# A change to a kernel

A Trainium2 kernel in raw Bass. Each change is traced through the code before it is run; then its result is given, and at the end why.

## The inputs

From the reference program:

~~~python
D_MODEL = 1024
BATCH = 1
SEQ = 256
DEPTH = 2
CTX_LEN = 256
GRID_W = 64
N_MIXERS = 2
N_HGRN = (DEPTH + 1) // 2
N_MAMBA = DEPTH // 2
EPS = 1e-6
HG_HEADS = 8
HG_KDIM = 128
HG_VDIM = D_MODEL // HG_HEADS
HG_KEY = HG_HEADS * HG_KDIM
HG_CHUNK = 16
HG_IN = 3 * HG_KEY + 2 * D_MODEL
HG_SPLITS = [HG_KEY, HG_KEY + D_MODEL, 2 * HG_KEY + D_MODEL, 3 * HG_KEY + D_MODEL]
MB_EXPAND = 2
MB_INNER = MB_EXPAND * D_MODEL
MB_HEADDIM = 64
MB_HEADS = MB_INNER // MB_HEADDIM
MB_GROUPS = 8
MB_HPG = MB_HEADS // MB_GROUPS
MB_STATE = 128
MB_GN = MB_GROUPS * MB_STATE
MB_CONV = 3
MB_CONV_CH = MB_INNER + 2 * MB_GN
MB_CHUNK = 64
MB_IN = MB_INNER + MB_CONV_CH + 2 * MB_HEADS
D_FF = 2816
kernel_name = 'hybrid_hgrn2_mamba2_prefix_dit'
_drawn_inputs = setup_inputs
def setup_inputs(seed: int = 0) -> dict:
    key = jax.random.key(seed)
    ks = jax.random.split(key, 24)
    nrm = lambda k, shape, s: jax.random.normal(k, shape, jnp.float32) * s
    D = D_MODEL
    dt0 = jnp.exp(jax.random.uniform(ks[15], (N_MAMBA, 2, MB_HEADS), jnp.float32)
                  * (math.log(0.1) - math.log(0.001)) + math.log(0.001))
    return {
        'x': nrm(ks[0], (BATCH, SEQ, D), 1.0),
        'c': nrm(ks[1], (BATCH, D), 1.0),
        'ctx': nrm(ks[2], (BATCH, CTX_LEN, D), 1.0),
        'c_ctx': nrm(ks[3], (D,), 1.0),
        'ada_w': nrm(ks[4], (DEPTH, D, 6 * D), D ** -0.5),
        'ada_b': nrm(ks[5], (DEPTH, 6 * D), 0.02),
        'pre_norm': 1.0 + nrm(ks[6], (DEPTH, 2, D), 0.05),
        'post_norm': 1.0 + nrm(ks[7], (DEPTH, 2, D), 0.05),
        'hg_w_in': nrm(ks[8], (N_HGRN, D, HG_IN), D ** -0.5),
        'hg_w_out': nrm(ks[9], (N_HGRN, D, D), D ** -0.5),
        'hg_norm': 1.0 + nrm(ks[10], (N_HGRN, D), 0.05),
        'hg_lb_logits': nrm(ks[11], (2, N_HGRN + 1, HG_KEY), 0.5),
        'mb_w_in': nrm(ks[12], (N_MAMBA, D, MB_IN), D ** -0.5),
        'mb_conv_w': nrm(ks[13], (N_MAMBA, MB_CONV, MB_CONV_CH), MB_CONV ** -0.5),
        'mb_conv_b': nrm(ks[14], (N_MAMBA, MB_CONV_CH), 0.02),
        'mb_dt_bias': dt0 + jnp.log(-jnp.expm1(-dt0)),
        'mb_a_log': jnp.log(jax.random.uniform(ks[16], (N_MAMBA, 2, MB_HEADS), jnp.float32, 1.0, 16.0)),
        'mb_d': 1.0 + nrm(ks[17], (N_MAMBA, MB_HEADS), 0.1),
        'mb_norm': 1.0 + nrm(ks[18], (N_MAMBA, MB_INNER), 0.05),
        'mb_w_out': nrm(ks[19], (N_MAMBA, MB_INNER, D), MB_INNER ** -0.5),
        'ffn_w_up': nrm(ks[20], (DEPTH, D, 2 * D_FF), D ** -0.5),
        'ffn_conv_w': nrm(ks[21], (DEPTH, 3, 3, D_FF), 1.0 / 3.0),
        'ffn_conv_b': nrm(ks[22], (DEPTH, D_FF), 0.02),
        'ffn_w_down': nrm(ks[23], (DEPTH, D_FF, D), D_FF ** -0.5),
    }
def setup_inputs(seed=0):
    import zlib
    import numpy as np
    out = dict(_drawn_inputs(seed))
    spreads = {}
    factors = {'mb_conv_b': 6.017, 'mb_d': 19.395, 'ffn_conv_b': 5.205}
    for name, (base, spread) in spreads.items():
        noise = np.random.default_rng([zlib.crc32(name.encode()), seed]).standard_normal(out[name].shape)
        drawn = base * np.exp(spread * noise) if base else spread * noise
        out[name] = jnp.asarray(drawn.astype(out[name].dtype))
    for name, factor in factors.items():
        out[name] = (out[name] * factor).astype(out[name].dtype)
    return out
~~~

## The kernel

This version passes the check below. Parts that the changes do not touch are left out, as marked.

~~~python
from contextlib import ExitStack
import concourse.bass as bass
from concourse import mybir
F32 = mybir.dt.float32
F32R = mybir.dt.float32r
U32 = mybir.dt.uint32
ALU = mybir.AluOpType
ACT = mybir.ActivationFunctionType
P = 128
D = 1024
SEQ = 256
T = 2 * SEQ
KT = D // P
# ... lines 14 to 26 left out
CLAMP = 2.0 ** 62
class Steps:
    def __init__(self, eng, sem):
        self.eng, self.sem, self.n = eng, sem, 0
# ... lines 31 to 34 left out
    def wait(self, n=None):
        self.eng.wait_ge(self.sem, self.n if n is None else n)
class PsumPlan:
# ... lines 38 to 40 left out
        self.total, self.count = 0, {e: 0 for e in freed}
        self.filled, self.read = 0, {e: 0 for e in freed}
    def add(self, key, bank, by):
        self.prev[key] = self.last.get(bank)
        self.total += 1
        self.index[key] = (self.total, bank)
        self.count[by] += 1
        self.by[key] = (by, self.count[by])
        self.last[bank] = key
    def loop(self, fills, reads):
        before = (self.total, dict(self.count))
# ... lines 52 to 59 left out
    def done(self, ins, key):
        self.filled += 1
        assert self.index[key][0] == self.filled, key
        ins.then_inc(self.ready, 1)
    def empty(self, ins, by, key):
        self.read[by] += 1
        assert self.by[key] == (by, self.read[by]), key
        ins.then_inc(self.freed[by], 1)
    def wait_emptied(self, eng, key):
        by, n = self.by[key]
        eng.wait_ge(self.freed[by], n)
    def bank(self, key):
        return self.index[key][1]
    def wait_free(self, pe, key):
        if self.prev[key] is not None:
            by, n = self.by[self.prev[key]]
            pe.wait_ge(self.freed[by], n)
    def wait_ready(self, eng, key):
        eng.wait_ge(self.ready, self.index[key][0])
# ... lines 79 to 83 left out
    at, out = 0, {}
# ... lines 85 to 88 left out
PROWS, NPROWS = rows(("c", 8), ("c_ctx", 8), ("ada_b", 96), ("pre", 32), ("post", 32), ("hg_norm", 8),
                     ("lb", 32), ("mb_cw", 96), ("mb_cb", 32), ("mb_norm", 16), ("ff_cb", 44), ("ff_cw", 396))
PSLOTS = -(-NPROWS // P)
def program(nc, a, out):
    ctx = ExitStack()
    sems = {}
    def sem(name):
        if name not in sems:
            sems[name] = ctx.enter_context(nc.semaphore(name))
        return sems[name]
    def sb(stack, name, shape, dt=F32):
        return stack.enter_context(nc.sbuf_tensor(name, shape, dt))
    xT = sb(ctx, "xT", [P, KT, T])
# ... lines 102 to 107 left out
    pv = sb(ctx, "pv", [P, NPROWS])
    mod = sb(ctx, "mod", [P, 2, 48, 2])
    nsc = sb(ctx, "nsc", [P, 2, 2, KT, 2])
    gsc = sb(ctx, "gsc", [P, 2, 2, KT, 2])
    ident = sb(ctx, "ident", [P, P])
    ones = sb(ctx, "ones", [P, P])
    eps = sb(ctx, "eps", [P, 1])
    sq = sb(ctx, "sq", [P, 2, T])
    tmp = sb(ctx, "tmp", [P, 2, T])
    rstd = sb(ctx, "rstd", [P, T])
    mbs = sb(ctx, "mbs", [64, 3])
    bank = [ctx.enter_context(nc.psum_tensor(f"bank{i}", [P, 512], F32)) for i in range(8)]
# ... lines 120 to 126 left out
    rows_out = sb(ff, "rows_out", [P, 2, D])
    ff.close()
    hg = ExitStack()
    araw = sb(hg, "araw", [P, 2, 4, 512])
    scc = sb(hg, "scc", [P, KT, 32])
# ... lines 132 to 141 stand in the diff
    kx2 = [sb(hg, f"kx2{d}", [P, 4, 2 * CH]) for d in range(2)]
    qx2 = [sb(hg, f"qx2{d}", [P, 4, 2 * CH]) for d in range(2)]
    gs = sb(hg, "gs", [P, 3, T])
    vtok = sb(hg, "vtok", [P, 2, 4, P])
    st = [sb(hg, f"st{d}", [P, 3, P]) for d in range(2)]
    ket = [sb(hg, f"ket{d}", [P, 4, P]) for d in range(2)]
    attm = [sb(hg, f"attm{d}", [P, 4, P]) for d in range(2)]
    mask = sb(hg, "mask", [P, 2, P], U32)
    lb = sb(hg, "lb", [P, 2, KT])
    omlb = sb(hg, "omlb", [P, 2, 2, KT])
    lbt = sb(hg, "lbt", [P, 3, 2, KT])
    keep = sb(hg, "keep", [P, NCH + 1, CH])
    keep4 = sb(hg, "keep4", [P, NCH + 1])
# ... lines 155 to 183 left out
    wd = [[sb(mb, f"wd{d}{i}", [P, 2, 2, P]) for i in range(2)] for d in range(2)]
    ysum = sb(mb, "ysum", [P, 2, T])
    yg = sb(mb, "yg", [P, T])
# ... lines 187 to 192 stand in the diff
    plan = PsumPlan(psum_ready, {"act": sem("psum_freed_by_act"), "dve": sem("psum_freed_by_dve")})
    ADA_FIRST = 4
# ... lines 195 to 209 stand in the diff
        ring["g"] += 1
    def skey(key, by):
        plan.add(key, 4 + ring["s"] % 3, by)
        ring["s"] += 1
    TILES = ([2, 3, 0, 1], [3, 2, 1, 0])
    def ada_key(h, slot):
        if h < HEADS:
            if 1 <= slot <= ada_of[h]:
                skey(("at", ada_start[h] + slot - 1), "dve")
            if slot < ada_of[h]:
                plan.add(("am", ada_start[h] + slot), 3, "act")
    for h in range(HEADS + 2):
        p = h - 1
        G, S = h < HEADS, 0 <= p < HEADS
# ... lines 224 to 256 left out
        for half in range(2):
# ... lines 258 to 274 left out
        G, S, Q = g < GROUPS, 0 <= p < GROUPS, q >= 0
# ... lines 276 to 314 left out
    for half in range(2):
        for t in range(2):
            plan.add(("out", t, half), 2 * t + half, ("act", "dve")[half])
    subs, done_at, lo_of, at = [], [], [], {}
    lo_count = {"dve": 0, "pool": 0}
    def sub(key, n, c, src, done, by="dve"):
        at[key] = len(subs)
# ... lines 322 to 335 left out
    def plan_ffn_subs(l):
        for half in range(2):
# ... lines 338 to 342 left out
            for m in range(KT):
                done = plan.index[("fy", l, m)][0] if half else ffp[l, 0, "down"][0] + m + 1
# ... lines 345 to 362 left out
    w_landed = [sem(f"w_landed{i}") for i in range(SLOTS)]
    w_hi = sem("w_hi")
    w_lo = {"dve": sem("w_lo_dve"), "pool": sem("w_lo_pool")}
# ... lines 366 to 377 stand in the diff
    hf_ready, hh_ready, hl_ready = sem("hf_ready"), sem("hh_ready"), sem("hl_ready")
    yl_ready, odd_ready = sem("yl_ready"), sem("odd_ready")
    q_ready = sem("q_ready")
# ... lines 381 to 414 left out
    pdma = []
    for name, src in pgroups:
        r, n, done = PROWS[name], src.shape[0], 0
        while done < n:
# ... lines 419 to 424 stand in the diff
    block = ctx.enter_context(nc.Block())
    @block.sync
    def _(sp):
        def load_params():
            for slot, r, k, src in pdma:
                sp.dma_start(prow[r:r + k, slot, :], src).then_inc(p_landed, 16)
            for i, name in enumerate(("mb_dt_bias", "mb_a_log")):
                sp.dma_start(mbs[:, i:i + 1], a[name].rearrange("l d (h o) -> (l d h) o", o=1)).then_inc(mbs_landed, 16)
            for d in range(2):
                sp.dma_start(mbs[32 * d:32 * d + 32, 2:3], a["mb_d"].rearrange("l (h o) -> (l h) o", o=1)).then_inc(mbs_landed, 16)
        def load(n):
            size, c, src = subs[n]
            if n >= SLOTS:
# ... lines 438 to 459 stand in the diff
                if 1 <= n <= ada_of[h]:
                    load_ada(ada_start[h] + n - 1)
        for n in range(5 * HEADS + SLOTS, len(subs)):
            load(n)
        for t in range(2):
            sp.wait_ge(rows_act, t + 1)
            sp.wait_ge(rows_dve, t + 1)
            sp.dma_start(out[0, t * P:(t + 1) * P, :], rows_out[:, t, :]).then_inc(stored, 16)
        sp.wait_ge(stored, 32)
    @block.gpsimd
    def _(pool):
        step = Steps(pool, pool_step)
# ... lines 472 to 480 left out
        step.wait()
# ... lines 482 to 485 left out
        step(pool.affine_select(out=maskf[:, 0, :], in_=maskf[:, 0, :], compare_op=ALU.is_ge, fill=0.0, base=0,
                                pattern=[[1, P]], channel_multiplier=-1))
        step(pool.affine_select(out=maskf[:, 1, :], in_=maskf[:, 1, :], compare_op=ALU.is_ge, fill=0.0, base=0,
                                pattern=[[-1, P]], channel_multiplier=1))
        step.wait()
        pool.tensor_copy(mask[:, :, :], maskf[:, :, :]).then_inc(consts, 1)
# ... lines 492 to 525 left out
        def y_low(n, ks):
            for k in ks:
                pool.wait_ge(hh_ready, (2 * n + 1) * KT + n * KT + k + 1)
# ... lines 529 to 535 stand in the diff
        def scale_odd(n, w):
            pool.wait_ge(rstd_ready, 2 * n + 2)
            for m in range(1, KT, 2):
                if m >= 2:
                    pool.wait_ge(x_new, KT * n + m - 1)
                pool.tensor_tensor(tmp[:, 1, 0:w], yT[:, m, 0:w], rstd[:, 0:w], ALU.mult).then_inc(odd_ready, 1)
# ... lines 542 to 550 left out
        step.wait()
# ... lines 552 to 557 left out
        for g in range(MB_GROUPS):
# ... lines 559 to 569 left out
            for d in range(2):
                r = slice(32 * d + 4 * g, 32 * d + 4 * g + 4)
                pool.tensor_tensor(hd(dx[d][:, :, :], 2), hd(xtok[:, 0:2, :], 2),
                                   dtk[:, 0:2, r].unsqueeze(3).to_broadcast([P, 2, 4, HD]), ALU.mult).then_inc(scaled_ready, 1)
# ... lines 574 to 583 left out
    def _(act):
        step = Steps(act, act_step)
        sqx, sqy = [0], [0]
        def split_hi(n, i=0, per=0):
            size = subs[n][0]
            act.wait_ge(w_landed[n % SLOTS], i * 16 + 16 * (n // SLOTS + 1))
            if n >= SLOTS:
                act.wait_ge(psum_ready, i * per + done_at[n - SLOTS])
            act.activation(wh[:, n % SLOTS, 0:size], wraw[:, n % SLOTS, 0:size], ACT.Copy).then_inc(w_hi, 1)
        def square(m, src, n, y=False):
            if m >= 2:
                user, norms = (sq_added, sqy) if y else (sq_used, sqx)
                act.wait_ge(user, norms[0] * (KT - 2 if y else KT - 1) + m - 1)
            act.activation(sq[:, m % 2, 0:n], src, ACT.Square).then_inc(sq_ready, 1)
            if m == KT - 1:
                (sqy if y else sqx)[0] += 1
        def squares(n=T):
            for m in range(KT):
                xs[0] += 1
                act.wait_ge(x_new, xs[0])
                square(m, xT[:, m, 0:n], n)
        xs, hf = [0], [0]
        def rsqrt(key, n, dim, dst=None, signal=None):
            dst = rstd if dst is None else dst
            plan.wait_ready(act, key)
            ins = act.activation(dst[:, 0:n], bank[plan.bank(key)][:, 0:n], ACT.Ln, scale=1.0 / dim, bias=eps[:, 0:1])
# ... lines 610 to 617 stand in the diff
        def ada_rows(n):
            key = ("am", n)
            plan.wait_ready(act, key)
            plan.empty(act.activation(asum[:, :], bank[plan.bank(key)][:, :], ACT.Copy), "act", key)
        def ada_slot(h, slot):
            if slot < ada_of[h]:
                ada_rows(ada_start[h] + slot)
# ... lines 625 to 628 left out
        act.dma_start(xrow[:, 0:2, :], a["x"][0].rearrange("(t p) c -> p t c", p=P)).then_inc(x_landed, 16)
        act.dma_start(xrow[:, 2:4, :], a["ctx"][0].rearrange("(t p) c -> p t c", p=P)).then_inc(x_landed, 16)
        exp_ln_tables()
        plan.wait_emptied(act, ("pv", 0))
        cc = pv[:, 0:16].rearrange("p (b k) -> p k b", b=2)
        act.activation(scc[:, :, 0:2], cc, ACT.Exp, scale=-1.0).then_inc(silu_c, 1)
        act.wait_ge(silu_c, 2)
# ... lines 636 to 658 stand in the diff
                act.wait_ge(oms_ready, r)
            act.activation(sq[:, 0, :], bank[7][:, :], ACT.Square).then_inc(osq_ready, 1)
        def head_rsqrt(r):
# ... lines 662 to 665 left out
            step.wait()
            act.activation(osm[:, 1, :], osm[:, 1, :], ACT.Exp, scale=-0.5).then_inc(or_ready, 1)
        def gate_exps(h, d):
# ... lines 669 to 683 left out
            step.wait()
# ... lines 685 to 702 left out
        def value_rows(h):
            key = ("vt", h)
            plan.wait_ready(act, key)
            src = bank[plan.bank(key)][:, :].rearrange("p (t v) -> p t v", t=4)
# ... lines 707 to 710 left out
        def ke_rows(h, d):
# ... lines 712 to 714 left out
            src = bank[plan.bank(("ke", h, d))][:, :].rearrange("p (t k) -> p t k", t=4)
            plan.empty(act.activation(ket[d][:, :, :], src, ACT.Copy), "act", ("ke", h, d))
        def y_high(ks, key):
            for k in ks:
                plan.wait_emptied(act, (key, k))
                act.activation(hh[:, k, :], yT[:, k, :], ACT.Copy).then_inc(hh_ready, 1)
        for h in range(HEADS):
# ... lines 722 to 739 left out
            step.wait()
# ... lines 741 to 771 left out
        def ffn_act(l, n, next_subs):
            silu_table()
            for half in range(2):
# ... lines 775 to 780 left out
                def tile(i, c, first=False):
# ... lines 782 to 786 left out
                    act.activation(conv[:, u, 0:n], bank[2 * u][:, 0:n], ACT.Identity,
                                   scale=pv[:, bass.ds(i * 2 + (cw + c), 1)],
                                   bias=pv[:, bass.ds(i * 2 + (cb + c), 1)]).then_inc(conv_start, 1)
# ... lines 790 to 796 left out
                def high(i, c):
                    act.wait_ge(psum_freed_dve, i * 4 + (v0 + 2 * c + 2))
                    act.activation(fh[:, bass.ds(i * 2 + c, 1), 0:n], prod[:, c % 2, 0:n].unsqueeze(1), ACT.Copy).then_inc(fh_ready, 1)
# ... lines 800 to 844 left out
        def centre(g, i, key, dst, n, tile):
            plan.wait_ready(act, key)
            act.activation(dst, bank[plan.bank(key)][:, 0:n], ACT.Identity, scale=prm("mb_cw", 32 + tile),
                           bias=prm("mb_cb", tile)).then_inc(centre_ready, 1)
# ... lines 849 to 866 left out
        for g in range(MB_GROUPS + 2):
# ... lines 868 to 898 left out
            if Q:
                act.wait_ge(yg_ready, q + 1)
                act.activation(sq[:, 0, :], yg[:, :], ACT.Square).then_inc(ygsq_ready, 1)
# ... lines 902 to 909 left out
            if Q:
                act.wait_ge(ygms_ready, q + 1)
                step(act.activation(msq[:, 1, :], msq[:, 0, :], ACT.Ln, scale=1.0 / 256, bias=eps[:, 0:1]))
                step.wait()
# ... lines 914 to 919 left out
            if S:
                for d in range(2):
# ... lines 922 to 925 left out
                    act.activation(hs[:, d, :], bank[plan.bank(key)][:, 0:256], ACT.Copy).then_inc(hs_ready, 1)
# ... lines 927 to 940 left out
            if G:
                silu_table()
                for key, dst in ((("xs", g, 0), xf[:, 0, :]), (("xs", g, 1), xf[:, 1, :]), (("b", g), bf[:, g % 2, :]),
                                 (("c", g), cf[:, g % 2, :])):
                    plan.wait_emptied(act, key)
                    act.activation(dst, dst, ACT.Silu).then_inc(conv_silu, 1)
# ... lines 947 to 968 left out
        for t in range(2):
            key = ("out", t, 0)
            plan.wait_ready(act, key)
            act.activation(rows_out[:, t, 0:512], bank[plan.bank(key)][:, :], ACT.Copy).then_inc(rows_act, 1)
    @block.vector
    def _(dve):
        step = Steps(dve, dve_step)
        V = dve
        def split_lo(n, i=0, lo=0, hi=None):
            size = subs[n][0]
            hi = size if hi is None else hi
            if lo == 0:
                dve.wait_ge(w_hi, i * 4 + (n + 1))
            s = n % SLOTS
            ins = dve.tensor_tensor(wl[:, s, lo:hi], wraw[:, s, lo:hi], wh[:, s, lo:hi].bitcast(F32), ALU.subtract)
            if hi == size:
                ins.then_inc(w_lo["dve"], 1)
        def ada_add(n):
            key = ("at", n)
            plan.wait_ready(dve, key)
            src = bank[plan.bank(key)][:, :].rearrange("p (c j b) -> p c j b", c=4, j=4)[:, :, :, 0:2]
            step.wait()
# ... lines 991 to 1007 stand in the diff
        def residual(l, s, n=T):
            rn[0] += 1
            dve.wait_ge(rstd_ready, rn[0])
            x0 = xn[0]
            step.wait()
            turned = {}
            for m in range(KT + 1):
                if m < KT and m % 2 == 0:
                    if m >= 2:
                        dve.wait_ge(x_new, x0 + m - 1)
                    turned[m] = step(V.tensor_tensor(tmp[:, m % 2, 0:n], yT[:, m, 0:n], rstd[:, 0:n], ALU.mult))
                if m >= 1:
# ... lines 1020 to 1023 left out
                    else:
                        step.wait(turned[k])
                    for b in range(n // SEQ):
                        r = slice(b * SEQ, (b + 1) * SEQ)
                        ins = V.scalar_tensor_tensor(out=xT[:, k, r], in0=tmp[:, k % 2, r], scalar=gsc[:, l, s, k, b:b + 1],
                                                     in1=xT[:, k, r], op0=ALU.mult, op1=ALU.add)
# ... lines 1030 to 1042 stand in the diff
                    step(V.tensor_tensor(t[:, 0:n], xT[:, m, 0:n], rstd[:, 0:n], ALU.mult))
                    step.wait()
                    for b in range(n // SEQ):
                        r = slice(b * SEQ, (b + 1) * SEQ)
# ... lines 1047 to 1079 stand in the diff
        step(V.reciprocal(lbt[:, 1, :, :], lbt[:, 1, :, :]))
        step.wait()
        step(V.tensor_tensor(lb[:, :, :], lbt[:, 0, :, :], lbt[:, 1, :, :], ALU.mult))
# ... lines 1083 to 1097 stand in the diff
            kv = bank[plan.bank(key)]
            if h >= 1:
                dve.wait_ge(inter_done, 2 * (h - 1) + d + 1)
            step(V.tensor_copy(st[d][:, 0, :], kv[:, 0:P]))
            for j in range(1, 3):
                end = 4 * TILES[d][j] + (3 if d == 0 else 0)
                step.wait()
# ... lines 1105 to 1108 left out
            plan.empty(ins, "dve", key)
# ... lines 1110 to 1124 left out
        def head_norm(r):
            dve.wait_ge(or_ready, r + 1)
            V.tensor_tensor(tmp[:, 0, :].rearrange("p (t v) -> p t v", t=4),
                            bank[7][:, :].rearrange("p (t v) -> p t v", t=4),
                            osm[:, 1, :].unsqueeze(2).to_broadcast([P, 4, P]), ALU.mult).then_inc(on_ready, 1)
# ... lines 1130 to 1135 left out
        def gate_products(h, d):
# ... lines 1137 to 1141 left out
            V.tensor_scalar(A[:, :], A[:, :], CLAMP, None, ALU.min).then_inc(e_clamped, 1)
# ... lines 1143 to 1162 left out
            step.wait()
# ... lines 1164 to 1167 left out
            V.tensor_tensor(ch(B), ch(C), ch(C)[:, :, mid:mid + 1].to_broadcast([P, NCH, CH]), ALU.subtract).then_inc(d_ready, 1)
            step.wait(small)
# ... lines 1170 to 1174 left out
            step.wait()
# ... lines 1176 to 1181 left out
            step.wait()
# ... lines 1183 to 1195 left out
            step.wait()
# ... lines 1197 to 1205 left out
            V.tensor_tensor(ch(B), ch(A), s[:, 2, :].unsqueeze(2).to_broadcast([P, NCH, CH]), ALU.mult).then_inc(qk_ready, 1)
            V.tensor_tensor(ch(Dd), ch(C), s[:, 1, :].unsqueeze(2).to_broadcast([P, NCH, CH]), ALU.mult).then_inc(qin_ready, 1)
        for h in range(HEADS):
# ... lines 1209 to 1218 left out
            V.tensor_scalar(g, g, CLAMP, None, ALU.min).then_inc(eg_clamped, 1)
# ... lines 1220 to 1344 left out
        def dt_rates():
# ... lines 1346 to 1354 left out
            step.wait()
# ... lines 1356 to 1358 left out
            step.wait()
            step(V.scalar_tensor_tensor(out=dtf[:, :], in0=u, scalar=0.0, in1=w, op0=ALU.max, op1=ALU.add))
            step.wait()
            step(V.tensor_scalar(e, dtf[:, :], acol[:, 0:1], -1.0, ALU.mult, ALU.mult))
            step.wait()
# ... lines 1364 to 1379 left out
            step.wait()
# ... lines 1381 to 1400 left out
        def conv_taps(g, i, key, dst, n, tile):
# ... lines 1402 to 1406 left out
            step.wait()
# ... lines 1408 to 1426 left out
        for g in range(MB_GROUPS + 2):
# ... lines 1428 to 1470 left out
            if Q:
                dve.wait_ge(ygr_ready, q + 1)
                V.tensor_tensor(yg[:, :].rearrange("p (t c) -> p t c", t=2), yg[:, :].rearrange("p (t c) -> p t c", t=2),
                                msq[:, 1, :].unsqueeze(2).to_broadcast([P, 2, 256]), ALU.mult).then_inc(yn_ready, 1)
# ... lines 1475 to 1479 left out
            if S:
                for d in range(2):
# ... lines 1482 to 1486 left out
                    step.wait()
# ... lines 1488 to 1495 left out
            if S:
# ... lines 1497 to 1507 left out
                step.wait()
# ... lines 1509 to 1530 left out
    def _(pe):
        def gemm(dst, w, hi, lo, nk, k0=0, need=None):
            skip = dict(skip_group_check=True) if k0 else {}
            for k in range(k0, nk):
                if need is not None:
                    need(k)
                W, L = w(wh, k), w(wl, k)
                pe.matmul(dst, W, hi(k), start=(k == 0), stop=False, **skip)
# ... lines 1539 to 1547 stand in the diff
                        continue
                    W, L = w(wh, k), w(wl, k)
                    pe.matmul(dst, W, hi(k), start=(k == 0), stop=False, skip_group_check=True)
                    pe.matmul(dst, W, lo(k), start=False, stop=False, skip_group_check=True)
                    ins = pe.matmul(dst, L, hi(k), start=False, stop=(k == KT - 1), skip_group_check=True)
                    if k == KT - 1:
                        finish(ins)
# ... lines 1555 to 1558 left out
        def tile_w(n, c=P):
            return lambda w, k: w[:, (n + k * c // SUB) % SLOTS, k * c % SUB:k * c % SUB + c]
        def project(key, n=T, k0=0):
# ... lines 1562 to 1564 left out
            plan.done(gemm(bank[plan.bank(key)][:, 0:n], tile_w(at[key]), hi, lo, KT, k0), key)
        def square_sum(key, n=T):
            plan.wait_free(pe, key)
            for m in range(KT):
                sqm[0] += 1
                pe.wait_ge(sq_ready, sqm[0])
                ins = pe.matmul(bank[7][:, 0:n], ones[:, :], sq[:, m % 2, 0:n], start=(m == 0), stop=(m == KT - 1))
                if m < KT - 1:
                    ins.then_inc(sq_used, 1)
# ... lines 1574 to 1585 stand in the diff
            plan.wait_free(pe, key)
            for t in range(4):
                ins = pe.transpose(bank[plan.bank(key)][:, t * P:(t + 1) * P], xrow[:, t, k * P:(k + 1) * P], ident[:, :])
            plan.done(ins, key)
        def ada_block(n):
# ... lines 1591 to 1599 stand in the diff
            plan.done(ins, key)
        def ada_turn(n):
            key = ("at", n)
            plan.wait_emptied(pe, ("am", n))
            plan.wait_free(pe, key)
            for c in range(4):
                ins = pe.transpose(bank[plan.bank(key)][:, c * P:(c + 1) * P], asum[:, c * P:(c + 1) * P], ident[:, :])
            plan.done(ins, key)
        def ada_slot(h, slot):
            if 1 <= slot <= ada_of[h]:
                ada_turn(ada_start[h] + slot - 1)
# ... lines 1611 to 1621 stand in the diff
            plan.wait_free(pe, key)
            for t in range(4):
                r = slice(t * P, (t + 1) * P)
                ins = pe.transpose(bank[plan.bank(key)][:, r], sq[:, 1, r], ident[:, :])
            plan.done(ins, key)
        def att(h, d):
# ... lines 1628 to 1630 left out
            for t in range(4):
                r = slice(t * P, (t + 1) * P)
                pe.matmul(bank[plan.bank(key)][:, r], gA[d][:, r], gC[d][:, r], start=True, stop=True)
# ... lines 1634 to 1668 left out
        def inter(h, d):
            pe.wait_ge(qin_ready, 2 * h + d + 1)
            plan.wait_emptied(pe, ("kv", h, d))
            for j in range(1, 4):
                t = TILES[d][j]
                r = slice(t * P, (t + 1) * P)
                ins = pe.matmul(bank[7][:, r], gD[d][h % 2][:, r], st[d][:, j - 1, :],
                                start=False, stop=(d == 1 and j == 3), skip_group_check=True)
            ins.then_inc(inter_done, 1)
        def o_turn(h):
# ... lines 1679 to 1681 left out
            for t in range(4):
                r = slice(t * P, (t + 1) * P)
                ins = pe.transpose(bank[plan.bank(key)][:, r], tmp[:, 0, r], ident[:, :])
            plan.done(ins, key)
        need_sub(2)
# ... lines 1687 to 1695 stand in the diff
                for key, w in products:
                    if k == 0:
                        plan.wait_free(pe, key)
# ... lines 1699 to 1702 left out
        def hg_early(ks, ms):
            need_sub(at["y", 0, ms[-1]])
            early(0, [(("y", 0, m), tile_w(at["y", 0, m])) for m in ms], ks, *act_tiles(), 1)
# ... lines 1706 to 1758 left out
        def y_square_sum(key, n):
# ... lines 1760 to 1764 left out
            pe.wait_ge(sq_ready, sqm[0])
# ... lines 1766 to 1771 left out
        def ffn_pe(l, n, hl_count):
# ... lines 1773 to 1775 left out
            for half in range(2):
# ... lines 1777 to 1788 left out
                with pe.Fori(0, pairs) as i:
                    for u in range(2):
                        for part in range(2):
                            by, count = lo_of[u0 + 2 * u + part]
                            pe.wait_ge(w_lo[by], i * 4 + count)
                            pe.wait_ge(psum_freed_dve, i * 4 + (v1 + 2 * u - 3 + part))
                            gemm(bank[2 * u + part][:, 0:n], tile_w(u0 + 2 * u + part), hi, lo, KT).then_inc(psum_ready, 1)
# ... lines 1796 to 1800 left out
                if half == 0:
                    with pe.Fori(0, KT // 2) as i:
                        for u in range(2):
                            for j in range(2):
                                by, count = lo_of[d0 + 2 * u + j]
                                pe.wait_ge(w_lo[by], i * 4 + count)
                            pe.wait_ge(plan.freed["act"], i * 2 + (reads["act"] + u - 1))
                            gemm(bank[4 + u][:, 0:n], tile_w(d0 + 2 * u), fhi, flo, nf, need=need).then_inc(psum_ready, 1)
# ... lines 1809 to 1823 left out
        for key in first:
# ... lines 1825 to 1866 left out
        for g in range(MB_GROUPS + 2):
# ... lines 1868 to 1929 left out
            if G:
# ... lines 1931 to 1934 left out
                for t in range(2):
                    dst, r = bank[plan.bank(key)][:, t * 256:(t + 1) * 256], slice(t * P, (t + 1) * P)
# ... lines 1937 to 1965 left out
        for half in range(2):
# ... lines 1967 to 1993 left out
~~~

## The check

Each version is built for the chip and then run in the instruction-level simulator with its race detector on. The run must end, and the outputs must be finite and agree with the reference within bounds. A version can fail by a data race, a semaphore race, a deadlock, NaN or inf, wrong values, a read of memory that it has not written, or a refusal by the build. The simulator fills memory that was never written with NaN and refuses most reads of bytes that still belong to an earlier tile.

## Change 1, to the kernel above

~~~diff
--- before.py
+++ after.py
@@ -132,10 +132,10 @@
     asum = sb(hg, "asum", [P, 512])
     ared = sb(hg, "ared", [P, 4, 2])
     osm = sb(hg, "osm", [P, 2, 4])
-    gA = [sb(hg, f"gA{d}", [P, T]) for d in range(2)]
-    gB = [sb(hg, f"gB{d}", [P, T]) for d in range(2)]
-    gC = [sb(hg, f"gC{d}", [P, T]) for d in range(2)]
-    gD = [[sb(hg, f"gD{d}{i}", [P, T]) for i in range(2)] for d in range(2)]
+    gates = sb(hg, "gates", [P, 10, T])
+    gA, gB, gC = [[gates[:, 2 * i + d, :] for d in range(2)] for i in range(3)]
+    gD = [[gates[:, 6 + 2 * d + i, :] for i in range(2)] for d in range(2)]
+    afirst = [araw[:, 0, :, :], araw[:, 1, :, :], gates[:, 0:4, :], gates[:, 4:8, :]]
     sm = sb(hg, "sm", [P, 2, 2, 5, NCH])
     kx1 = [sb(hg, f"kx1{d}", [P, 8, CH]) for d in range(2)]
     qx1 = [sb(hg, f"qx1{d}", [P, 8, CH]) for d in range(2)]
@@ -187,6 +187,7 @@
     msq = sb(mb, "msq", [P, 2, 2])
     mb.close()
     qt = tmp[:, 1, :]
+    sq4 = [sq[:, 0, :], sq[:, 1, :], tmp[:, 0, :], tmp[:, 1, :]]
     maskf = sq[:, 1, 0:2 * P].rearrange("p (d s) -> p d s", d=2)
     prow = gs[:, :, :].rearrange("p a b -> p (a b)")[:, 0:PSLOTS * P].rearrange("p (s c) -> p s c", s=PSLOTS)
     psum_ready = sem("psum_ready")
@@ -195,15 +196,17 @@
     SUM_AT = 1
     ada_of = [3, 3, 3, 3, 2, 2, 2, 2]
     ada_start = [ADA_FIRST + sum(ada_of[:h]) for h in range(HEADS + 1)]
-    for s in range(PSLOTS):
-        plan.add(("pv", s), s % 3, "dve")
+    plan.add(("pv", 0), 0, "dve")
     for k in range(KT):
-        plan.add(("xt", k), (PSLOTS + k) % 3, "act" if k % 2 else "dve")
+        plan.add(("xt", k), (1 + k) % 3, "act" if k % 2 else "dve")
     for n in range(ADA_FIRST):
         if n == SUM_AT:
             plan.add(("ss", "pre", 0, 0), 7, "act")
         plan.add(("am", n), 3, "act")
-        plan.add(("at", n), 3, "dve")
+        plan.add(("at", n), 4 + n % 2, "dve")
+    for s in range(1, PSLOTS):
+        plan.add(("pv", s), 4 + s % 3, "dve")
+    ada_order = [0, 2, 1, 3] + list(range(4, 24))
     ring = {"g": 0, "s": 0}
     def gkey(key, by):
         plan.add(key, ring["g"] % 3, by)
@@ -366,12 +369,13 @@
     def wait_sub(eng, n):
         by, count = lo_of[n]
         eng.wait_ge(w_lo[by], count)
-    a_landed = [sem("a_landed0"), sem("a_landed1")]
+    a_landed = [sem(f"a_landed{i}") for i in range(4)]
     a_used = sem("a_used")
     mbs_landed = sem("mbs_landed")
-    x_landed, p_landed, stored = sem("x_landed"), sem("p_landed"), sem("stored")
+    x_landed, p_landed, p_landed0, stored = sem("x_landed"), sem("p_landed"), sem("p_landed0"), sem("stored")
     consts = sem("consts")
     silu_c, lb_step = sem("silu_c"), sem("lb_step")
+    first_sq, first_sum = sem("first_sq"), sem("first_sum")
     sq_ready, sq_used, sq_added = sem("sq_ready"), sem("sq_used"), sem("sq_added")
     rstd_ready = sem("rstd_ready")
     x_new = sem("x_new")
@@ -419,6 +423,13 @@
             k = min(n - done, P - (r + done) % P)
             pdma.append(((r + done) // P, (r + done) % P, k, src[done:done + k, :]))
             done += k
+    pdma0 = [x for x in pdma if x[0] == 0]
+    pdma = [x for x in pdma if x[0]]
+    def ada_half(n, half):
+        if n < ADA_FIRST:
+            i = 2 * n + half
+            return afirst[i % 4], a_landed[i % 4], 16 * (i // 4 + 1)
+        return afirst[half], a_landed[half], 16 * (n - 1)
     def prm(name, i, n=1):
         r = PROWS[name] + i
         return pv[:, r:r + n]
@@ -438,22 +449,27 @@
                 wait_sub(sp, n - SLOTS)
             sp.dma_start(wraw[:, n % SLOTS, 0:size].rearrange("p (k c) -> p k c", c=c), src).then_inc(w_landed[n % SLOTS], 16)
         def load_ada(n):
-            l, c = n // 12, 512 * (n % 12)
+            l, c = ada_order[n] // 12, 512 * (ada_order[n] % 12)
+            user = n - 2 if n <= ADA_FIRST else n - 1
             for half in range(2):
-                if n >= 1:
+                if user >= 0:
                     if half == 0:
-                        sp.wait_ge(a_used, n)
+                        sp.wait_ge(a_used, user + 1)
                     else:
-                        plan.wait_ready(sp, ("am", n - 1))
-                sp.dma_start(araw[:, half, :, :],
-                             a["ada_w"][l][half * 512:half * 512 + 512, c:c + 512].rearrange("(k p) c -> p k c", p=P))\
-                    .then_inc(a_landed[half], 16)
+                        plan.wait_ready(sp, ("am", user))
+                raw, landed, _ = ada_half(n, half)
+                sp.dma_start(raw, a["ada_w"][l][half * 512:half * 512 + 512, c:c + 512].rearrange("(k p) c -> p k c", p=P))\
+                    .then_inc(landed, 16)
+        for slot, r, k, src in pdma0:
+            sp.dma_start(prow[r:r + k, slot, :], src).then_inc(p_landed0, 16)
+        load_ada(0)
+        for n in range(3):
+            load(n)
+        load_ada(1)
+        load_ada(2)
         load_params()
-        for n in range(ADA_FIRST):
-            load_ada(n)
-            if n < 2:
-                load(2 * n)
-                load(2 * n + 1)
+        load_ada(3)
+        load(3)
         for h in range(HEADS):
             for n in range(5):
                 load(5 * h + n + SLOTS)
@@ -529,7 +545,7 @@
                 pool.tensor_tensor(hl[:, k, :], yT[:, k, :], hh[:, k, :].bitcast(F32), ALU.subtract).then_inc(yl_ready, 1)
         def add_square(n, m, w):
             if 1 <= m < KT - 1:
-                pool.wait_ge(sq_ready, KT * (2 * n + 1) + m + 1)
+                pool.wait_ge(sq_ready, KT * 2 * n + m + 1)
                 if m > 1:
                     pool.wait_ge(sq_added, (KT - 2) * n + m - 1)
                 pool.tensor_tensor(sq[:, m % 2, 0:w], sq[:, m % 2, 0:w], sq[:, 1 - m % 2, 0:w], ALU.add).then_inc(sq_added, 1)
@@ -610,8 +626,8 @@
             plan.empty(ins, "act", key)
             plan.wait_emptied(act, key)
             act.activation(dst[:, 0:n], dst[:, 0:n], ACT.Exp, scale=-0.5).then_inc(signal or rstd_ready, 1)
-        def h_high(n=T):
-            for m in range(KT):
+        def h_high(n=T, ms=range(KT)):
+            for m in ms:
                 hf[0] += 1
                 act.wait_ge(hf_ready, hf[0])
                 act.activation(hh[:, m, 0:n], tmp[:, m % 2, 0:n], ACT.Copy).then_inc(hh_ready, 1)
@@ -636,23 +652,28 @@
         step(act.activation(scc[:, :, 0:2], scc[:, :, 0:2], ACT.Ln, bias=1.0))
         step.wait()
         act.activation(scc[:, :, 0:2], scc[:, :, 0:2], ACT.Exp, scale=-1.0).then_inc(silu_c, 1)
+        act.wait_ge(consts, 1)
+        for k in range(KT):
+            if k % 2:
+                plan.wait_ready(act, ("xt", k))
+                plan.empty(act.activation(xT[:, k, :], bank[plan.bank(("xt", k))][:, :], ACT.Copy), "act", ("xt", k))
+            plan.wait_emptied(act, ("xt", k))
+            if k >= 4:
+                act.wait_ge(first_sum, k - 3)
+            act.activation(sq4[k % 4], xT[:, k, :], ACT.Square).then_inc(first_sq, 1)
+        ada_rows(0)
+        rsqrt(("ss", "pre", 0, 0), T, D)
+        for j in range(3):
+            split_hi(j)
+        ada_rows(1)
+        h_high(ms=range(2))
+        ada_rows(2)
+        h_high(ms=range(2, 4))
+        ada_rows(3)
+        h_high(ms=range(4, KT))
         act.wait_ge(lb_step, 1)
         act.activation(lbt[:, 0:2, :, :], lbt[:, 0:2, :, :], ACT.Exp).then_inc(lb_step, 1)
-        for k in range(1, KT, 2):
-            plan.wait_ready(act, ("xt", k))
-            plan.empty(act.activation(xT[:, k, :], bank[plan.bank(("xt", k))][:, :], ACT.Copy), "act", ("xt", k))
-        for n in range(ADA_FIRST):
-            if n == SUM_AT:
-                for k in range(KT):
-                    plan.wait_emptied(act, ("xt", k))
-                    square(k, xT[:, k, :], T)
-                act.wait_ge(consts, 1)
-                rsqrt(("ss", "pre", 0, 0), T, D)
-            ada_rows(n)
-            if n in (1, 2):
-                split_hi(2 * n - 2)
-                split_hi(2 * n - 1)
-        h_high()
+        split_hi(3)
         def head_square(r):
             act.wait_ge(inter_done, 2 * r + 2)
             if r:
@@ -991,17 +1012,18 @@
             plan.empty(V.tensor_reduce(ared[:, :, :], src.rearrange("p c j b -> p c b j"), mybir.AxisListType.X, ALU.add),
                        "dve", key)
             plan.wait_emptied(dve, key)
-            dst = mod[:, :, :, :].rearrange("p l j b -> p (l j) b")[:, 4 * n:4 * n + 4, :]
-            step(V.tensor_tensor(dst, ared[:, :, :], prm("ada_b", 4 * n, 4).unsqueeze(2).to_broadcast([P, 4, 2]), ALU.add))
+            j = 4 * ada_order[n]
+            dst = mod[:, :, :, :].rearrange("p l j b -> p (l j) b")[:, j:j + 4, :]
+            step(V.tensor_tensor(dst, ared[:, :, :], prm("ada_b", j, 4).unsqueeze(2).to_broadcast([P, 4, 2]), ALU.add))
         def ada_slot(h, slot):
             if 1 <= slot <= ada_of[h]:
                 ada_add(ada_start[h] + slot - 1)
-        def norm_scales(l, s):
-            w = prm("pre", (2 * l + s) * KT, KT).unsqueeze(2).to_broadcast([P, KT, 2])
-            sc = mod[:, l, (3 * s + 1) * KT:(3 * s + 2) * KT, :]
-            step(V.tensor_scalar(nsc[:, l, s, :, :], sc, 1.0, None, ALU.add))
+        def norm_scales(l, s, ks=slice(0, KT)):
+            w = prm("pre", (2 * l + s) * KT, KT)[:, ks].unsqueeze(2).to_broadcast([P, ks.stop - ks.start, 2])
+            sc = mod[:, l, (3 * s + 1) * KT + ks.start:(3 * s + 1) * KT + ks.stop, :]
+            step(V.tensor_scalar(nsc[:, l, s, ks, :], sc, 1.0, None, ALU.add))
             step.wait()
-            step(V.tensor_tensor(nsc[:, l, s, :, :], nsc[:, l, s, :, :], w, ALU.mult))
+            step(V.tensor_tensor(nsc[:, l, s, ks, :], nsc[:, l, s, ks, :], w, ALU.mult))
         def gate_scales(l, s):
             w = prm("post", (2 * l + s) * KT, KT).unsqueeze(2).to_broadcast([P, KT, 2])
             step(V.tensor_tensor(gsc[:, l, s, :, :], mod[:, l, (3 * s + 2) * KT:(3 * s + 3) * KT, :], w, ALU.mult))
@@ -1030,13 +1052,14 @@
                     ins.then_inc(x_new, 1)
             xn[0] += KT
         xn, rn, odd = [0], [0], [0]
-        def modulated(l, s, n=T):
-            rn[0] += 1
+        def modulated(l, s, n=T, ms=range(KT)):
+            if ms[0] == 0:
+                rn[0] += 1
             dve.wait_ge(rstd_ready, rn[0])
             step.wait()
             base = hfn[0]
-            for m in range(KT + 1):
-                if m < KT:
+            for m in range(ms[0], ms[-1] + 2):
+                if m <= ms[-1]:
                     if m >= 2:
                         dve.wait_ge(hl_ready, base + m - 1)
                     t = tmp[:, m % 2, :]
@@ -1047,33 +1070,58 @@
                         ins = V.tensor_scalar(t[:, r], t[:, r], nsc[:, l, s, m, b:b + 1],
                                               mod[:, l, 3 * s * KT + m, b:b + 1], ALU.mult, ALU.add)
                     ins.then_inc(hf_ready, 1)
-                if m >= 1:
+                if m > ms[0]:
                     k = m - 1
                     dve.wait_ge(hh_ready, hhn[0] + k + 1)
                     V.tensor_tensor(hl[:, k, 0:n], tmp[:, k % 2, 0:n], hh[:, k, 0:n].bitcast(F32),
                                     ALU.subtract).then_inc(hl_ready, 1)
-            hfn[0] += KT
-            hhn[0] += KT
+            if ms[-1] == KT - 1:
+                hfn[0] += KT
+                hhn[0] += KT
         hfn, hhn = [0], [0]
-        for s in range(PSLOTS):
+        def params(s):
             plan.wait_ready(dve, ("pv", s))
             n = min(P, NPROWS - s * P)
             plan.empty(V.tensor_copy(pv[:, s * P:s * P + n], bank[plan.bank(("pv", s))][:, 0:n]), "dve", ("pv", s))
-            if s == 0:
-                dve.wait_ge(silu_c, 1)
-                V.tensor_scalar(scc[:, :, 0:2], scc[:, :, 0:2], CLAMP, None, ALU.min).then_inc(silu_c, 1)
-                dve.wait_ge(silu_c, 3)
-                cc = pv[:, 0:16].rearrange("p (b k) -> p k b", b=2)
-                V.tensor_tensor(scc[:, :, 0:2], scc[:, :, 0:2], cc, ALU.mult).then_inc(silu_c, 1)
+        def first_add(m):
+            dve.wait_ge(first_sq, m + 1)
+            if m > 1:
+                dve.wait_ge(first_sum, m - 1)
+            V.tensor_tensor(sq4[m % 4], sq4[m % 4], sq4[(m - 1) % 4], ALU.add).then_inc(first_sum, 1)
+        params(0)
+        dve.wait_ge(silu_c, 1)
+        V.tensor_scalar(scc[:, :, 0:2], scc[:, :, 0:2], CLAMP, None, ALU.min).then_inc(silu_c, 1)
+        dve.wait_ge(silu_c, 3)
+        cc = pv[:, 0:16].rearrange("p (b k) -> p k b", b=2)
+        V.tensor_tensor(scc[:, :, 0:2], scc[:, :, 0:2], cc, ALU.mult).then_inc(silu_c, 1)
+        for k in range(KT):
+            if k % 2 == 0:
+                plan.wait_ready(dve, ("xt", k))
+                plan.empty(V.tensor_copy(xT[:, k, :], bank[plan.bank(("xt", k))][:, :]), "dve", ("xt", k))
+            elif k >= 3:
+                for j in range(k - 2, k):
+                    first_add(j)
+        ada_add(0)
+        for j in range(3):
+            split_lo(j)
+        ada_add(1)
+        step.wait()
+        norm_scales(0, 0, slice(0, 4))
+        plan.wait_emptied(dve, ("xt", KT - 1))
+        modulated(0, 0, T, range(4))
+        for n in range(2, ADA_FIRST):
+            ada_add(n)
+        step.wait()
+        norm_scales(0, 0, slice(4, KT))
+        modulated(0, 0, T, range(4, KT))
+        for s in range(1, PSLOTS):
+            params(s)
         plan.wait_emptied(dve, ("pv", PSLOTS - 1))
         lg = prm("lb", 0, 32).rearrange("p (d i k) -> p d i k", d=2, i=2)
         step(V.tensor_tensor(lbt[:, 2, :, :], lg[:, :, 0, :], lg[:, :, 1, :], ALU.max))
         step.wait()
         step(V.tensor_tensor(lbt[:, 0, :, :], lg[:, :, 0, :], lbt[:, 2, :, :], ALU.subtract))
         V.tensor_tensor(lbt[:, 1, :, :], lg[:, :, 1, :], lbt[:, 2, :, :], ALU.subtract).then_inc(lb_step, 1)
-        for k in range(0, KT, 2):
-            plan.wait_ready(dve, ("xt", k))
-            plan.empty(V.tensor_copy(xT[:, k, :], bank[plan.bank(("xt", k))][:, :]), "dve", ("xt", k))
         dve.wait_ge(lb_step, 2)
         step(V.tensor_tensor(lbt[:, 1, :, :], lbt[:, 0, :, :], lbt[:, 1, :, :], ALU.add))
         step.wait()
@@ -1083,15 +1131,7 @@
         step.wait()
         step(V.tensor_scalar(omlb[:, 0, :, :], lb[:, :, :], -1.0, 1.0, ALU.mult, ALU.add))
         step(V.tensor_scalar(omlb[:, 1, :, :], lb[:, :, :], -1.0, None, ALU.add))
-        for n in range(ADA_FIRST):
-            ada_add(n)
-            if n in (1, 2):
-                split_lo(2 * n - 2)
-                split_lo(2 * n - 1)
-        step.wait()
-        norm_scales(0, 0)
-        plan.wait_emptied(dve, ("xt", KT - 1))
-        modulated(0, 0)
+        split_lo(3)
         def states(h, d):
             key = ("kv", h, d)
             plan.wait_ready(dve, key)
@@ -1539,9 +1579,9 @@
                 pe.matmul(dst, W, lo(k), start=False, stop=False, **skip)
                 ins = pe.matmul(dst, L, hi(k), start=False, stop=(k == nk - 1), **skip)
             return ins
-        def by_tile(count, products, n=T):
+        def by_tile(count, products, n=T, ks=range(KT)):
             hi, lo = act_tiles(n)
-            for k in range(KT):
+            for k in ks:
                 pe.wait_ge(hl_ready, count + k + 1)
                 for dst, w, nk, finish in products:
                     if k >= nk:
@@ -1574,12 +1614,13 @@
             plan.done(ins, key)
         sqm = [0]
         pe.wait_ge(consts, 1)
-        pe.wait_ge(p_landed, 16 * len(pdma))
-        for s in range(PSLOTS):
+        def param_turn(s):
             key = ("pv", s)
             plan.wait_free(pe, key)
             n = min(P, NPROWS - s * P)
             plan.done(pe.transpose(bank[plan.bank(key)][:, 0:n], prow[0:n, s, :], ident[0:n, 0:n]), key)
+        pe.wait_ge(p_landed0, 16 * len(pdma0))
+        param_turn(0)
         pe.wait_ge(x_landed, 32)
         for k in range(KT):
             key = ("xt", k)
@@ -1591,9 +1632,10 @@
             key = ("am", n)
             plan.wait_free(pe, key)
             for half in range(2):
-                pe.wait_ge(a_landed[half], 16 * (n + 1))
+                raw, landed, count = ada_half(n, half)
+                pe.wait_ge(landed, count)
                 for j in range(4):
-                    ins = pe.matmul(bank[plan.bank(key)][32 * j:32 * j + 32, :], scc[:, 4 * half + j, :], araw[:, half, j, :],
+                    ins = pe.matmul(bank[plan.bank(key)][32 * j:32 * j + 32, :], scc[:, 4 * half + j, :], raw[:, j, :],
                                     start=(half == 0), stop=(half == 1))
                 if half == 0:
                     ins.then_inc(a_used, 1)
@@ -1611,11 +1653,16 @@
             if slot < ada_of[h]:
                 ada_block(ada_start[h] + slot)
         pe.wait_ge(silu_c, 4)
-        for n in range(ADA_FIRST):
-            if n == SUM_AT:
-                square_sum(("ss", "pre", 0, 0))
-            ada_block(n)
-            ada_turn(n)
+        ada_block(0)
+        ada_turn(0)
+        key = ("ss", "pre", 0, 0)
+        plan.wait_free(pe, key)
+        pe.wait_ge(first_sum, KT - 2)
+        pe.matmul(bank[7][:, :], ones[:, :], sq4[(KT - 2) % 4], start=True, stop=False)
+        pe.wait_ge(first_sq, KT)
+        plan.done(pe.matmul(bank[7][:, :], ones[:, :], sq4[(KT - 1) % 4], start=False, stop=True), key)
+        ada_block(1)
+        ada_turn(1)
         def v_turn(h):
             key = ("vt", h)
             plan.wait_emptied(pe, ("v", h))
@@ -1687,9 +1734,20 @@
         for key in (("v", 0), ("g", 0), ("q", 0)):
             plan.wait_free(pe, key)
         dst = lambda key: bank[plan.bank(key)][:, :]
-        by_tile(0, [(dst(("v", 0)), tile_w(0), KT, lambda ins: plan.done(ins, ("v", 0))),
+        products = [(dst(("v", 0)), tile_w(0), KT, lambda ins: plan.done(ins, ("v", 0))),
                     (dst(("g", 0)), tile_w(1), KT, lambda ins: plan.done(ins, ("g", 0))),
-                    (dst(("q", 0)), tile_w(2), KT - 1, None)])
+                    (dst(("q", 0)), tile_w(2), KT - 1, None)]
+        by_tile(0, products, T, range(2))
+        ada_block(2)
+        by_tile(0, products, T, (2,))
+        ada_turn(2)
+        ada_block(3)
+        by_tile(0, products, T, (3,))
+        ada_turn(3)
+        pe.wait_ge(p_landed, 16 * len(pdma))
+        for s in range(1, PSLOTS):
+            param_turn(s)
+        by_tile(0, products, T, range(4, KT))
         def early(n, products, ks, hi, lo, tile):
             for k in ks:
                 pe.wait_ge(yl_ready, n * KT + k // tile + 1)
~~~

### Trace

1. The hunks in order.
 - gA to gD become views of `gates` [P,10,T]; `afirst` names four ada buffers.
 - `sq4` names four square slots in `sq` and `tmp`.
 - The plan moves pv1.. after at3, puts "at" on banks 4 and 5, and adds `ada_order`.
 - New semaphores are a_landed2, a_landed3, p_landed0, first_sq and first_sum; `pdma` is split; SP loads are reordered.
 - Pool's sq_ready count changes. ACT, DVE and PE openings are reordered; `modulated`, `norm_scales`, `h_high` and `by_tile` take ranges.

2. Does `gates` change space or shape? It holds 10·512·4 = 20480 bytes per partition, as the ten old tensors did. gA uses slices 0,1; gB 2,3; gC 4,5; gD 6..9. All are distinct, so only early use is new.

3. Ada buffers. n=0 uses araw 0/1; n=1 uses gates 0:4 and 4:8; n=2 araw; n=3 gates; from n=4, araw. Counts: n=0,1 wait 16, n=2,3 wait 32, n=4 waits 16·3=48, and n=5 waits 64. Each matches the loads on that semaphore. Reuse: n=2 and n=3 have `user` 0 and 1, n=4 has 2, n=5 has 4. Half 0 waits `a_used >= user+1`, half 1 waits am(user). No reused buffer is overwritten early, and two DMAs on one semaphore are never both in flight.

4. Can gate work for head 0 overwrite gates before am3 reads it? Gate work starts from ("g",0), whose psum_ready index follows am3, at3 and pv1..pv6. PE finishes its matmuls in program order according to the Trainium skill's page "TensorE: Matmul & The Clock Gate", so am3 has finished reading. `xrow` is allocated in left-out lines; whether it shares bytes with gates cannot be seen. `prow` is in `gs`, which is separate.

5. Plan order against PE: pv0, xt0..7, am0, at0, ss, am1, at1, am2, at2, am3, at3, pv1..pv6, v0, g0. PE issues `done` in that order, as `by_tile` finishes only at k=7. ACT empties xt1,3,5,7, am0, ss, am1, am2, am3. DVE empties pv0, xt0,2,4,6, at0..at3, pv1... All asserts hold. Banks: xt0 takes 1, xt2 takes 0 after pv0; pv1 takes 5 after at3; pv3 takes 4 after at2; pv4 takes 5 after pv1.

6. Is `asum` overwritten while at(n) reads it? Formerly bank 3 tied them. Now ACT's `ada_rows(n+1)` waits for am(n+1), whose psum_ready value lies above at(n)'s. Finished transposes are therefore implied. `ared` is guarded by `step.wait()` in `ada_add`.

7. First squares. Adds m=1,2 run at k=3, m=3,4 at k=5, m=5,6 at k=7. Add 1 gives slot 1 = s0+s1; add 4 puts s0..s4 in slot 0; add 6 puts s0..s6 in slot 2. PE multiplies slot 2 after first_sum 6 and slot 3 (s7) after first_sq 8: the total is complete. Overwrite check: square 4 waits first_sum 1, when add 1 has read slot 0; square 7 waits 4, when add 4 has read slot 3. Each add waits its predecessor. DVE copies xt4 before add 4 and xt6 before add 6, so ACT's squares never wait in a cycle.

8. `maskf` lies in sq slot 1, but ACT waits `consts` 1 before squaring. `tmp` is then overwritten by `modulated`: it waits rstd_ready 1, which follows ss ready, so both PE reads and all adds and squares are done. xT is ordered too, by ACT's emptied waits and rstd_ready.

9. Values in mod. Order 0,2,1,3 means after at0 and at1 mod has chunks 0..3 and 8..11, exactly shift and scale for m 0..3. Then blocks 1 and 3 give 4..7 and 12..15. `ada_b` occupies parameter rows 16..111 and pre 0..7 rows 112..119, all in slot 0. DVE's own pv0 copy is ordered through silu_c. `step.wait()` stands before both reads of mod.

10. `modulated` split. First call m=0..4: m=2 waits hl 1, and k=3 closes at m=4. Second call m=4 waits hl 3, skips the hl part, m=5 waits hl 4, m=8 closes k=7. The bases remain 0 until the end, and rn grows only once.

11. Could the interleave deadlock? DVE gives hl 2 during m=2, before it needs hh 3. PE then runs am2; ACT's `ada_rows(2)` goes on to hh 3 and 4. DVE gives hl 3, 4; PE does tile 2, at2, am3, tile 3; ACT's `ada_rows(3)` frees at3. DVE adds at2, at3. PE at pv4 waits for pv1's copy, which comes after the second `modulated`; that needs only ACT. ACT waits lb_step after its h_high calls, so this closes. SP's load_ada(2) needs am0 and load_ada(3) needs am1, both independent of later loads.

12. Parameter DMAs: slot 0 counts on p_landed0, the rest on p_landed with the filtered length, so no partial count is met. split_lo(3) follows split_hi(3), count order 0..3 kept; `need_sub(2)` needs only three.

13. Open groups in banks 0..2 meet ada matmuls in bank 3 and transposes in 4..6. By the Trainium skill's page "PSUM — Partial Sum Buffer", first_mm clears only its own bank, so the sums survive. `start=(k == 0)` fires once over the split ranges, and skip_group_check is set.

14. sq_ready: the first norm no longer counts. Before y norm n come n y and n x norms, so `KT * 2 * n` is right. sqx, sqm and sq_used all start one norm later together. Any fixed count in unprinted lines cannot be checked.

15. Weighing: no printed line yields a fault. The riskiest new access is the ada load into gates and its later reuse, closed by the psum_ready order of am3 before ("g",0). The remaining doubt is the placement of `xrow` and hidden counts. The forecast is a pass.

Verdict before the run: it passes the check (chance of passing: 83 in 100).

### Result

The version passed the check.

## Why change 1 passed

A near version failed with a data race:

~~~text
RaceCondition: Single-core race (core 0)
READ(tmp) without proper synchronization with prior op WRITE(tmp) which is DVE instruction #13, but this READ is only synchronized with DVE instructions through #12.
Prior Instruction I-3744 : DVE TensorTensor wait:S[first_sum]>=5 out=[dt.float32@tmp_set:[[1024, 128], [1, 512]]] in=[dt.float32@tmp_set:[[1024, 128], [1, 512]], dt.float32@sq_set+512:[[1024, 128], [1, 512]]] op=AluOpType.add  update:S[first_sum]++1
[cut]
~~~

From that version to this one:

~~~diff
--- before.py
+++ after.py
@@ -1102,5 +1102,4 @@
                 for j in range(k - 2, k):
                     first_add(j)
-        first_add(KT - 2)
         ada_add(0)
         for j in range(3):
~~~

The risky spot is the new running sum of squares over the four slots of `sq4`. The loop calls `first_add(j)` in pairs: 1 and 2 at k=3, 3 and 4 at k=5, 5 and 6 at k=7. Each add from the second on reads what the previous add wrote. It waits through `dve.wait_ge(first_sum, m - 1)`, a count that covers that write only if every m is issued once. PE's `pe.wait_ge(first_sum, KT - 2)` also takes the sixth increment as the final sum.

The near version issued `first_add(KT - 2)` once more after the loop. The named prior instruction waits for `first_sum` 5, writes `tmp` and reads `sq_set+512`, which is add 6. By the printed order it is the thirteenth DVE instruction. The repeat again waits only for 5, met by the twelfth, while it reads and rewrites `tmp[:, 0, :]`. The message prints only the prior instruction and cuts the reader, but it says that the reader is synchronised only through the twelfth: that is the repeat's wait for 5, while PE's wait for 6 would cover the thirteenth, so the repeat is the reader. PE's read for count 6 would also be unordered with the repeat's write, and the sum would count slot 1 twice (not run).

The rule comes from the message and the Trainium skill's Vector engine page: same-engine program order does not make a read after a write safe; a semaphore does. The passing loop already ends with add 6, and its counts match.

The trace in hindsight. The forecast was right. Step 7 decided it: it ran the adds by hand, put m=5,6 at k=7, and matched `first_sum` 6 with slot 2 and `first_sq` 8 with slot 3. The near version's fault lies in exactly this count. Recounted: 20480 bytes for `gates`, landing counts 48 and 64 for n=4 and n=5, seven parameter slots from 800 rows, rows 112..119 for the pre norm, and hl waits of 1, 3 and 4. Steps 4 and 14 left doubts on unprinted lines, the placement of `xrow` and the fixed counts elsewhere; the pass settles both for the check, not for a chip.

To carry over. When a chained in-place sum is split into calls inside an unrolled loop, list every call index once and match each wait, and the consumer's final count, to the increment of the write it reads; a repeated index keeps the old wait value and leaves its predecessor uncovered.
